# A change to a kernel

A Trainium2 kernel in raw Bass. Each change is traced through the code before it is run; then its result is given, and at the end why.

## The inputs

From the reference program:

~~~python
D_MODEL = 1024
BATCH = 1
SEQ = 256
DEPTH = 2
N_MIXERS = 2
D_FF = 2816
HG_HEADS = 8
HG_KEY = D_MODEL // HG_HEADS
HG_VAL = D_MODEL // HG_HEADS
HG_CHUNK = 64
FOX_HEADS = 16
FOX_HEAD_DIM = D_MODEL // FOX_HEADS
Q_BLOCK = 128
N_HG_LAYERS = (DEPTH + 1) // 2
N_FOX_LAYERS = DEPTH // 2
EPS = 1e-6
MASK_VALUE = -1e30
MIN_GATE = 1e-30
N_MEM = 256
N_MIXERS_2 = 3
HEAD_DIM = 64
MIX_HEADS = 12
MIX_WIDTH = MIX_HEADS * HEAD_DIM
XA_HEADS = 4
XA_WIDTH = XA_HEADS * HEAD_DIM
OUT_IN = MIX_WIDTH + XA_WIDTH
ROPE_THETA = 500000.0
ROT_DIM = HEAD_DIM // 4
LN_EPS = 1e-5
RMS_EPS = 1e-6
DEEPNORM_ALPHA = (2.0 * DEPTH) ** 0.25
DEEPNORM_BETA = (8.0 * DEPTH) ** -0.25
NSA_KV_HEADS = 4
NSA_GROUP = MIX_HEADS // NSA_KV_HEADS
NSA_KV_WIDTH = NSA_KV_HEADS * HEAD_DIM
CMP_LEN = 32
CMP_STRIDE = 16
CMP_HIDDEN = 128
SEL_BLOCK = 64
SEL_TOPK = 16
WINDOW = 512
NSA_QBLOCK = 32
NSA_IN = MIX_WIDTH + 6 * NSA_KV_WIDTH + 3 * MIX_HEADS + XA_WIDTH
MLA_Q_RANK = 256
MLA_KV_RANK = 128
def setup_inputs(seed=0):
    out = dict(first_inputs(seed))
    for name, value in second_inputs(seed + 1).items():
        if name != "x":
            out[name + "_2"] = value
    return out
def setup_inputs(seed=0):
    import zlib
    import numpy as np
    out = dict(_drawn_inputs(seed))
    spreads = {}
    factors = {'fox_q_norm_g': 6.041,
     'fox_k_norm_g': 5.54,
     'nsa_cmp_pe_2': 7.529,
     'mla_q_norm_2': 8.0,
     'mla_kv_norm_2': 8.0,
     'moe_b_grp_2': 8.0,
     'moe_b_exp_2': 8.0}
    for name, (base, spread) in spreads.items():
        noise = np.random.default_rng([zlib.crc32(name.encode()), seed]).standard_normal(out[name].shape)
        drawn = base * np.exp(spread * noise) if base else spread * noise
        out[name] = __import__('jax').numpy.asarray(drawn.astype(out[name].dtype))
    for name, factor in factors.items():
        out[name] = (out[name] * factor).astype(out[name].dtype)
    return out
~~~

## The kernel

This version passes the check below. Parts that the changes do not touch are left out, as marked.

~~~python
from contextlib import ExitStack
import numpy as np
import concourse.bass as bass
from concourse import mybir
F32 = mybir.dt.float32
F32R = mybir.dt.float32r
BF16 = mybir.dt.bfloat16
I32 = mybir.dt.int32
U32 = mybir.dt.uint32
ALU = mybir.AluOpType
ACT = mybir.ActivationFunctionType
X_AXIS = mybir.AxisListType.X
ds = bass.ds
P = 128
D = 1024
KD = D // P
T = 256
TT = T // P
FF = 2816
HG_H, HG_CHUNK = 8, 64
FOX_H, HD = 16, 64
# ... lines 22 to 25 left out
E_N, E_FF, G_N, E_G = 16, 512, 4, 4
# ... lines 27 to 31 left out
SLOTS = 3
# ... lines 33 to 37 left out
C_IDENT, C_ONES, C_EPS, C_LNEPS = 0, 128, 256, 257
# ... lines 39 to 51 left out
def constants():
    c = np.zeros((P, N_CONST), np.float32)
    i = np.arange(P)
    c[:, C_IDENT:C_IDENT + P] = np.eye(P)
    c[:, C_ONES:C_ONES + P] = 1.0
    for first, half, at in [(0, 8, C_ROTN), (64, 8, C_ROTN), (64, 16, C_ROTM)]:
# ... lines 58 to 63 left out
        seen = (np.arange(N_CMP)[None, :] * CMP_STRIDE + CMP_LEN - 1) <= (q * P + t)[:, None]
# ... lines 65 to 93 left out
    def wait(self, eng, n=None):
        eng.wait_ge(self.sem, self.n if n is None else n)
class Ring:
    def __init__(self, ctx, nc, slots):
        self.slots = slots
        self.full = [ctx.enter_context(nc.semaphore(f"slot_full_{s}")) for s in range(SLOTS)]
        self.free = [ctx.enter_context(nc.semaphore(f"slot_free_{s}")) for s in range(SLOTS)]
        self.targets, self.landed = [], [0] * SLOTS
    def plan(self, dmas):
        n = len(self.targets)
        self.landed[n % SLOTS] += 16 * dmas
        self.targets.append(self.landed[n % SLOTS])
        return n
    def slot(self, n):
        return self.slots[:, n % SLOTS, :]
    def wait_free(self, eng, n, turns=0):
        eng.wait_ge(self.free[n % SLOTS], n // SLOTS + 1 + turns)
    def wait_full(self, eng, n, more=0):
        eng.wait_ge(self.full[n % SLOTS], self.targets[n] + more)
class Banks:
    def __init__(self, ctx, nc, psum):
        self.psum = psum
        self.ready = [ctx.enter_context(nc.semaphore(f"bank_ready_{b}")) for b in range(4)]
        self.free = [ctx.enter_context(nc.semaphore(f"bank_free_{b}")) for b in range(4)]
# ... lines 118 to 128 left out
    def claim(self, pe, name):
        n = self.number[name]
        if n >= 4:
            pe.wait_ge(self.free[n % 4], n // 4)
# ... lines 133 to 138 left out
    def read(self, ins, name):
        ins.then_inc(self.free[self.number[name] % 4], 1)
    def release(self, eng, name):
        eng.sem_inc(self.free[self.number[name] % 4], 1)
    def wait_read(self, eng, name):
        n = self.number[name]
        eng.wait_ge(self.free[n % 4], n // 4 + 1)
R_NORM, R_LB, R_HGN, R_LNG, R_LNB, R_FQ, R_FK, R_MQ, R_MKV, N_ROWS = 0, 48, 56, 57, 89, 121, 122, 123, 125, 126
class Core:
    def __init__(self, ctx, nc, a):
        self.ctx, self.nc, self.a = ctx, nc, a
        f32 = lambda n, s, d=F32: ctx.enter_context(nc.sbuf_tensor(n, s, d))
        self.ring = Ring(ctx, nc, f32("weight_ring", [P, SLOTS, SLOT]))
# ... lines 152 to 171 left out
        with ExitStack() as split:
            split.enter_context(nc.sbuf_tensor("before_units", [P, ARENA + 4 * KD * T], F32))
# ... lines 174 to 185 left out
        self.std, self.rstd = f32("std", [P, T]), f32("rstd", [P, T])
# ... lines 187 to 212 left out
        self.moe = dict((n, s("moe_" + n)) for n in (
            "gu_used", "dn_used", "gu_hi", "dn_hi", "gu_lo", "dn_lo", "silu", "hidden", "turned", "ht_hi", "ht_lo",
            "gathered", "xs_hi", "xs_lo", "y_hi", "y_lo", "scattered", "added",
            "grouped", "shifted", "exped", "placed", "spread", "gates", "planned"))
# ... lines 217 to 220 left out
        self.ln_sq, self.ln_centred, self.ln_rstd, self.ln_scaled, self.ln_last = (
            s("ln_" + n) for n in ("sq", "centred", "rstd", "scaled", "last"))
# ... lines 223 to 230 left out
        self.wz, self.bf = f32("fox_w_z", [P, KD, FOX_H]), f32("fox_b_f", [FOX_H, 1])
        self.wz_split = f32("fox_w_z_split", [P, 2, KD, FOX_H], F32R)
# ... lines 233 to 236 left out
        self.act_seq, self.dve_seq, self.pool_seq = Counted(s("act_seq")), Counted(s("dve_seq")), Counted(s("pool_seq"))
    def small_loads(self):
        a = self.a
        loads = [
            (self.wz[:], a["fox_w_in"][0][:, 4 * D:4 * D + FOX_H].rearrange("(k p) n -> p k n", p=P)),
# ... lines 242 to 259 left out
    def const(self, at, n, p=P):
        return self.c[0:p, at:at + n]
    @property
    def ident(self):
        return self.const(C_IDENT, P)
    @property
    def ones(self):
        return self.const(C_ONES, P)
class Start:
# ... lines 269 to 276 left out
    def sp(self, eng):
# ... lines 278 to 280 left out
        eng.dma_start(xt, k.a["x"].rearrange("o (t p) d -> p (o t) d", p=P)).then_inc(r.full[self.fill % SLOTS], 16)
# ... lines 282 to 285 left out
        for at, n, src in [
            (R_NORM, 48, a["norm_g"].rearrange("l n (k p) -> (l n k) p", p=P)),
            (R_LB, 8, a["hg_lb_logits"].rearrange("l (k p) -> (l k) p", p=P)),
            (R_HGN, 1, a["hg_out_norm_g"]),
            (R_LNG, 32, a["ln_g_2"].rearrange("l n (k p) -> (l n k) p", p=P)),
            (R_LNB, 32, a["ln_b_2"].rearrange("l n (k p) -> (l n k) p", p=P)),
# ... lines 292 to 322 left out
    def dve(self, dve):
# ... lines 324 to 337 left out
        dve.sem_inc(k.ring.free[self.fill % SLOTS], 1)
class RmsNorm:
    def __init__(self, k, row):
# ... lines 341 to 343 left out
        self.std, self.rstd, self.eps_var = small[:, 0:T + TT], small[:, T + TT:2 * (T + TT)], small[:, 3 * T:4 * T]
        self.by_row = self.rstd[:, 0:T]
# ... lines 346 to 350 left out
    def by_column(self, t):
        return self.rstd[:, T + t:T + t + 1]
# ... lines 353 to 381 left out
    def act_std(self, act):
        k = self.k
        src = k.banks.wait(act, f"norm{self.i}")[:, 0:T + TT]
        k.banks.read(act.activation(self.std, src, ACT.Sqrt, bias=k.const(C_EPS, 1), scale=1.0 / D), f"norm{self.i}")
    def dve_root(self, dve):
        k = self.k
        k.banks.wait_read(dve, f"norm{self.i}")
        dve.reciprocal(self.rstd, self.std).then_inc(k.norm_rstd, 1)
        dve.wait_ge(k.norm_rstd, self.i + 1)
    def dve_eps(self, dve, heads_width):
        dve.scalar_tensor_tensor(out=self.eps_var[0:1], in0=self.std[0:1, 0:T], scalar=heads_width * EPS, in1=self.std[0:1, 0:T],
                                 op0=ALU.mult, op1=ALU.mult).then_inc(self.eps_ready, 1)
class Ffn:
    PARTS = 3
    following = mixer = None
    def __init__(self, k, steps, sources, row):
# ... lines 398 to 406 left out
        self.body = 2 * SLOTS
# ... lines 408 to 412 left out
    def sp(self, eng):
        k, r, half = self.k, self.k.ring, self.body // 2
        turns = (self.steps // 2) // half
        def load(f, i, more):
            n = self.fills[f]
            r.wait_free(eng, n, more)
            slot, full = r.slot(n), r.full[n % SLOTS]
# ... lines 420 to 428 left out
        with eng.Fori(0 if self.j0 else 1, turns) as i:
            for f in range(half):
                load(f, i, i * (half // SLOTS))
        for f in range(turns * half, self.steps // 2):
            load(f, 0, 0)
    def first_load(self, eng):
        k, r, n = self.k, self.k.ring, self.fills[0]
        r.wait_free(eng, n)
        slot, full = r.slot(n), r.full[n % SLOTS]
# ... lines 438 to 448 left out
    def act_first_gate(self, act):
        k = self.k
        act.wait_ge(k.first_gate, 16)
        act.sem_inc(k.ring.full[self.fills[0] % SLOTS], 16)
# ... lines 453 to 497 left out
    def dve_release(self, dve, j, base):
        if j % 2 == 1:
            dve.wait_ge(self.k.out_lo, base + 1)
            dve.sem_inc(self.k.ring.free[self.fills[j // 2] % SLOTS], 1)
    def dve_normed(self, dve, j, base):
        k, b = self.k, j % 2
        dve.wait_ge(k.gu_ready, base + 3)
        for part in range(2):
            dve.tensor_tensor(k.normed[:, part, b], self.ring_bank(b)[:, part * T:(part + 1) * T], k.rstd[:], ALU.mult).then_inc(k.gu_normed, 1)
# ... lines 507 to 530 left out
        k, at = self.k, (part * KD + kk) * P
# ... lines 532 to 654 left out
    def act_std(self, act):
        k = self.k
        act.wait_ge(k.norm_sum, self.ffn + 1)
        act.activation(k.std[:], self.ring_bank(2)[:, 0:T], ACT.Sqrt, bias=k.const(C_EPS, 1), scale=1.0 / D).then_inc(k.norm_std, 1)
# ... lines 659 to 682 left out
    def dve_root(self, dve):
        k = self.k
        dve.wait_ge(k.norm_std, self.ffn + 1)
        dve.reciprocal(k.rstd[:], k.std[:]).then_inc(k.norm_rstd, 1)
# ... lines 687 to 719 left out
    def dve_residual(self, dve):
# ... lines 721 to 727 left out
        dve.sem_inc(k.out_used, 1)
# ... lines 729 to 763 left out
class Mixer:
# ... lines 765 to 768 left out
        for at in range(0, len(blocks), per_fill):
# ... lines 770 to 773 left out
    def sp_blocks(self, eng, names=None):
        k, last = self.k, None
        for n, i, src in [self.block_fill[name] for name in names or self.block_fill]:
# ... lines 777 to 780 left out
            eng.dma_start(k.ring.slot(n)[:, i * 2048:i * 2048 + KD * width].rearrange("p (k n) -> p k n", k=KD),
                          src.rearrange("(k p) n -> p k n", p=P)).then_inc(k.ring.full[n % SLOTS], 16)
# ... lines 783 to 923 left out
    def release(self, eng, fill):
        eng.sem_inc(self.k.ring.free[fill % SLOTS], 1)
# ... lines 926 to 946 left out
    def sp_out(self, eng):
        k = self.k
        for half, n in enumerate(self.out_fills):
            k.ring.wait_free(eng, n)
            eng.dma_start(k.ring.slot(n)[:, 0:4096].rearrange("p (k n) -> p k n", k=KD),
                          self.w_out[:, half * 512:(half + 1) * 512].rearrange("(k p) n -> p k n", p=P)
                          ).then_inc(k.ring.full[n % SLOTS], 16)
# ... lines 954 to 986 left out
class Hgrn2(Mixer):
    STEPS, PER_STEP = 16, 2
    def __init__(self, k, norm):
# ... lines 990 to 1009 left out
        ar = k.arena
        part = lambda n: ar[:, n * 2048:(n + 1) * 2048].rearrange("p (h t) -> p h t", h=HG_H)
        self.q, self.kk, self.f, self.g = part(0), part(1), part(2), part(3)
        self.og, self.cross = part(0), ar[:, 2 * 2048:2 * 2048 + 1024].rearrange("p (h t) -> p h t", h=HG_H)
        self.score = ar[:, 4 * 2048:5 * 2048].rearrange("p (m t) -> p m t", m=16)
        self.v = ar[:, 6 * 2048:7 * 2048].rearrange("p (t d) -> p t d", t=TT)
        self.decay, at = [self.f], 5 * 2048
        for n in range(1, 7):
            width = T >> n
            self.decay.append(ar[:, at:at + HG_H * width].rearrange("p (h t) -> p h t", h=HG_H))
            at += HG_H * width
        self.root = k.std[0:HG_H]
        s = lambda n: k.s("hg_" + n)
        self.f_ready, self.scored, self.stepped, self.placed = s("f"), s("scored"), s("stepped"), s("placed")
        self.o_ready, self.o_sq, self.root_ready, self.cat_ready = s("o"), s("o_sq"), s("root"), s("cat")
        self.scaled, self.acted = s("scaled"), s("acted")
    def sp(self, eng):
        k = self.k
        self.sp_blocks(eng)
        for half, n in enumerate(self.v_fills):
            k.ring.wait_free(eng, n)
            eng.dma_start(k.ring.slot(n)[:, 0:4096].rearrange("p (k n) -> p k n", k=KD),
                          k.a["hg_w_in"][0][:, 2 * D + half * 512:2 * D + (half + 1) * 512].rearrange("(k p) n -> p k n", p=P)
                          ).then_inc(k.ring.full[n % SLOTS], 16)
# ... lines 1034 to 1066 left out
    def pe(self, pe):
# ... lines 1068 to 1099 left out
        for h in range(HG_H):
            v = [self.v[:, t, h * P:(h + 1) * P] for t in range(TT)]
            pe.matmul(k.acc[:, h, 0:P], v[0], self.score[:, 2 * h], start=True, stop=True)
            pe.matmul(k.acc[:, h, P:T], v[0], self.cross[:, h], start=True, stop=False)
            last = pe.matmul(k.acc[:, h, P:T], v[1], self.score[:, 2 * h + 1], start=False, stop=True)
            if h % 2:
                last.then_inc(self.o_ready, 1)
        out = b.claim(pe, "hg_n")[0:HG_H, 0:T]
        for h in range(HG_H):
            pe.wait_ge(self.o_sq, h // 2 + 1)
            last = pe.matmul(out, k.const(C_ROW + 7 - h, HG_H), k.sq[:, h], start=h == 0, stop=h == HG_H - 1)
        b.filled(last, "hg_n")
        for n in range(4):
            out = b.claim(pe, f"hg_r{n}")
            if n == 0:
# ... lines 1115 to 1122 stand in the diff
        k, b = self.k, self.k.banks
        act.wait_ge(k.const_ready, 16)
        self.act_head(act)
        for i, name in enumerate(self.names):
            part, n = name[3], int(name[4])
            inside = {"hg_z0": (11, 12, 13), "hg_z1": (13, 14, 15), "hg_z2": (16, 17, 17), "hg_z3": (19, 20, 20)}.get(name)
            self.act_pieces(act, inside[0] if inside else self.ahead(name))
            if part == "v":
                for t in range(TT):
                    src = b.wait(act, f"hg_v{n}{t}")
                    b.read(act.activation(self.v[:, t, n * 512:(n + 1) * 512], src, ACT.Copy, scale=self.norm.by_column(t)), f"hg_v{n}{t}")
# ... lines 1134 to 1155 left out
        src = b.wait(act, "hg_n")[0:HG_H, 0:T]
        b.read(act.activation(self.root, src, ACT.Sqrt, bias=k.const(C_EPS, 1, HG_H), scale=1.0 / P), "hg_n")
# ... lines 1158 to 1160 left out
    def dve_step(self, dve, i):
# ... lines 1162 to 1166 left out
        if level < 0:
            dve.tensor_tensor(self.q[:, hs], self.q[:, hs], self.f[:, hs], ALU.mult).then_inc(self.stepped, 1)
            eye = k.ident.unsqueeze(1).to_broadcast([P, 8, P])
# ... lines 1170 to 1173 left out
        if level < 6:
            flat = lambda t, a: t[:, hs].rearrange("p h t -> p (h t)").rearrange("p (b a l) -> p b a l", a=2, l=L)[:, :, a, :]
            decay = lambda a: (self.decay[level][:, hs].rearrange("p h t -> p (h t)").rearrange("p (b a) -> p b a", a=2)[:, :, a:a + 1]
                               .to_broadcast([P, 4 * nb, L]))
            keys, queries, ahead, behind = flat(self.kk, 0), flat(self.q, 1), decay(1), decay(0)
        else:
            keys, queries = self.kk[:, hs, 0:L], self.q[:, hs, T - L:T]
            ahead, behind = by[:, :, 0, 1:2].to_broadcast([P, 4, L]), by[:, :, 1, 0:1].to_broadcast([P, 4, L])
# ... lines 1182 to 1188 left out
        mask = k.const(C_LEVEL + level * P, P).bitcast(U32).rearrange("p (b a l) -> p b a l", a=2, l=L)[:, :, 1, :]
        to = self.score[:, ms].rearrange("p m (b a l) -> p m b a l", a=2, l=L)[:, :, :, 1, :]
        dve.wait_ge(self.placed, i - 1)
        dve.copy_predicated(to, mask.unsqueeze(1).to_broadcast([P, 8, nb // 2, L]),
                            src.rearrange("p m (b l) -> p m b l", l=L)).then_inc(self.placed, 1)
    def dve(self, dve):
# ... lines 1195 to 1211 left out
        def scale(part, n):
            name = f"hg_{part}{n}"
            src = b.wait(dve, name).rearrange("p (h t) -> p h t", h=2)
            rstd = self.norm.by_row.unsqueeze(1).to_broadcast([P, 2, T])
            i = 4 * "zqg".index(part) + n
            to = (self.g if part == "g" else self.q)[:, 2 * n:2 * n + 2]
            dve.tensor_tensor(to, src, rstd, ALU.mult).then_inc(self.scaled, 1)
# ... lines 1219 to 1258 left out
        dve.reciprocal(self.root, self.root).then_inc(self.root_ready, 1)
# ... lines 1260 to 1271 left out
class Attention(Mixer):
# ... lines 1273 to 1288 left out
    def causal_unit(self, head, queries, keys, values, scale, gate=None, first=True, bias=None):
# ... lines 1290 to 1293 left out
        return dict(head=head, scores=scores, n=(P, T), masks=[k.const(C_CAUSAL + 256, P), k.const(C_CAUSAL + 128, T)], scale=scale,
                    gate=gate, values=values, spans=(T, P), blocks=((0, T), (1, 0), (1, P)), first=first)
    def full_unit(self, head, queries, keys, values, scale):
        k = self.k
        return dict(head=head, scores=[[(queries[:, t * P:(t + 1) * P], keys)] for t in range(TT)], n=(T, T),
                    masks=[k.const(C_CAUSAL, T)] * TT, scale=scale, gate=None, values=values, spans=(T, T),
# ... lines 1300 to 1315 left out
        last = [None, None]
        for t, at, n in self.tiles(pair[0]):
# ... lines 1318 to 1346 left out
        at = 0
# ... lines 1348 to 1420 left out
    def dve_weight(self, dve, j):
# ... lines 1422 to 1432 left out
        for t, at, w in self.tiles(pair[0]):
            e = self.pr[j % self.DEEP][:, :, at:at + w]
            ins = dve.tensor_tensor(e, e, weight[:, t].unsqueeze(2).to_broadcast([P, 2, w]), ALU.mult)
# ... lines 1436 to 1444 left out
class Fox(Attention):
    def __init__(self, k, norm):
        self.k, self.norm = k, norm
        a, ar, b = k.a, k.arena, k.banks
# ... lines 1449 to 1458 left out
                b.plan("fox_z")
            if name == "fox_k1":
                norm.plan_bank()
            if name in ("fox_q1", "fox_g1"):
                b.plan(*[f"fox_b{'k' if name == 'fox_q1' else 'q'}{n}" for n in range(4)])
        for h, n in enumerate(self.v_fills):
            self.plan_rows([f"fox_v{h}0", f"fox_v{h}1"], n, k.ring.slot(n)[:, 0:4096].rearrange("p (k n) -> p k n", k=KD), 512)
        self.plan_out_pieces()
        self.names += ["fox_v00", "fox_v10"]
        part = lambda n: ar[:, n * 2048:(n + 1) * 2048].rearrange("p (h t) -> p h t", h=8)
        self.q, self.kk, self.g = part(0), part(1), part(2)
        self.bq, self.bk = k.bias_rows[:, 0], k.bias_rows[:, 1]
# ... lines 1471 to 1477 stand in the diff
        self.sq_ready, self.sq_used, self.root_ready, self.rroot_ready, self.spread_ready = (
            s("sq"), s("sq_used"), s("root"), s("rroot"), s("spread"))
        self.z_step, self.c_ready, self.bias_ready, self.bias_rows, self.cat_ready = s("z"), s("c"), s("bias"), s("bias_rows"), s("cat")
        self.raw_ready, self.normed, self.wz_ready, self.scaled = s("raw"), s("normed"), s("wz"), s("scaled")
        units = []
        for h in range(FOX_H):
            pair, half = divmod(h, 2)
            at = slice(half * HD, (half + 1) * HD)
            units.append(self.causal_unit(h, self.q[at, pair], self.kk[at, pair], [self.v[:, m, h * HD:(h + 1) * HD] for m in range(TT)],
                                          HD ** -0.5, bias=(self.bq[at, pair], self.bk[at, pair])))
        self.plan_units("fox", units, ar[:, 12288:14336])
    def sp(self, eng):
        k = self.k
        self.sp_blocks(eng)
        for half, n in enumerate(self.v_fills):
            k.ring.wait_free(eng, n)
            eng.dma_start(k.ring.slot(n)[:, 0:4096].rearrange("p (k n) -> p k n", k=KD),
                          k.a["fox_w_in"][0][:, 2 * D + half * 512:2 * D + (half + 1) * 512].rearrange("(k p) n -> p k n", p=P)
                          ).then_inc(k.ring.full[n % SLOTS], 16)
        eng.wait_ge(self.c_ready, 5)
        eng.wait_ge(self.bias_ready, 4)
        for half in range(2):
            for row, to, src in ((0, self.bq, self.c_hi), (1, self.bq, self.c_lo), (32, self.bk, self.n_hi), (33, self.bk, self.n_lo)):
                row += half * HD
                eng.dma_start(to[row:row + 1].bitcast(F32), src[half:FOX_H:2, :].bitcast(F32)).then_inc(self.bias_rows, 16)
        self.sp_out(eng)
    def pe(self, pe):
# ... lines 1505 to 1507 left out
        out = b.claim(pe, "fox_z")[0:FOX_H, 0:T]
# ... lines 1509 to 1517 left out
        for i, name in enumerate(self.names[:12]):
            if i >= 2:
                self.pe_columns(pe, name)
            if 1 <= i < 9:
                if i == 1:
                    continue
                kind, n = "kq"[(i - 1) // 4], (i - 1) % 4
                pe.wait_ge(self.sq_ready, i)
                for m in ((0, 1) if i == 2 else (n,)):
                    for j in (2 * m, 2 * m + 1):
                        last = pe.matmul(self.sums[kind], k.const(C_HEADS + 14 - 2 * j, FOX_H), k.sq[:, j], start=j == 0, stop=False,
                                         skip_group_check=True)
                    if n < 3:
                        last.then_inc(self.sq_used, 1)
                if n == 3:
                    pe.wait_ge(self.norm.eps_ready, 1)
                    pe.matmul(self.sums[kind], k.ones[0:1, 0:FOX_H], self.norm.eps_var[0:1], start=False, stop=True,
                              skip_group_check=True).then_inc(self.sq_used, 1)
            if name in ("fox_q1", "fox_g1"):
                kind = "k" if name == "fox_q1" else "q"
                pe.wait_ge(self.spread_ready, 1)
                pe.wait_ge(self.rroot_ready, 1 if kind == "k" else 2)
# ... lines 1540 to 1546 stand in the diff
            self.pe_rows(pe, [f"fox_v{half}0", f"fox_v{half}1"])
        b.wait_read(pe, "fox_v11")
        pe.wait_ge(self.normed, 8)
        pe.wait_ge(self.bias_ready, 4)
        pe.wait_ge(self.bias_rows, 128)
        self.pe_units(pe)
        self.pe_out(pe)
    def act(self, act):
        k, b = self.k, self.k.banks
        act.wait_ge(k.small_ready, k.small_all)
        act.activation(k.wz_split[:, 0], k.wz[:], ACT.Copy).then_inc(self.wz_ready, 1)
        self.act_head(act)
        def root(kind):
            act.wait_ge(self.sq_used, 4 if kind == "k" else 8)
            act.activation(self.roots[kind], self.sums[kind], ACT.Sqrt, scale=1.0 / HD).then_inc(self.root_ready, 1)
        for name in self.names:
# ... lines 1563 to 1571 left out
            if name == "fox_g0":
                root("q")
# ... lines 1574 to 1582 left out
            if name == "fox_q0":
                root("k")
# ... lines 1585 to 1589 left out
            if name == "fox_q2":
                act.wait_ge(self.z_step, 3)
                act.activation(self.ez, self.ez, ACT.Ln, bias=k.const(C_ONES, 1, FOX_H)).then_inc(self.z_step, 1)
        self.act_units(act)
        self.act_out(act)
    def dve(self, dve):
# ... lines 1596 to 1607 left out
        def norm(kind):
            to, row = (self.kk, R_FK) if kind == "k" else (self.q, R_FQ)
            for n in range(4):
                hs, name = slice(2 * n, 2 * n + 2), f"fox_b{kind}{n}"
# ... lines 1612 to 1614 left out
                dve.wait_ge(self.normed, n + 1 + (4 if kind == "q" else 0))
                b.release(dve, name)
        def rroot(kind):
            dve.wait_ge(self.root_ready, 1 if kind == "k" else 2)
            dve.reciprocal(self.roots[kind], self.roots[kind]).then_inc(self.rroot_ready, 1)
        src = b.wait(dve, "fox_z")[0:FOX_H, 0:T]
        seq.inc(dve.tensor_tensor(self.zb, src, self.norm.by_row[0:FOX_H], ALU.mult))
        seq.wait(dve)
        b.release(dve, "fox_z")
        dve.tensor_scalar(self.zb, self.zb, k.bf[0:FOX_H, 0:1], None, ALU.add).then_inc(self.z_step, 1)
        for name in self.names:
            self.dve_pieces(dve, self.ahead(name))
            if name[4] == "g":
                n = int(name[5])
                src = b.wait(dve, name).rearrange("p (h t) -> p h t", h=2)
                dve.tensor_tensor(self.g[:, 2 * n:2 * n + 2], src, self.norm.by_row.unsqueeze(1).to_broadcast([P, 2, T]),
# ... lines 1631 to 1637 left out
            if name == "fox_q3":
# ... lines 1639 to 1643 left out
                dve.tensor_tensor_scan(self.cc, k.const(C_CAUSAL, T, FOX_H), self.ez, 0.0, ALU.add, ALU.add).then_inc(self.c_ready, 1)
# ... lines 1645 to 1650 left out
                dve.tensor_scalar(self.n_lo, self.c_lo.bitcast(F32), -1.0, None, ALU.mult).then_inc(self.c_ready, 1)
        self.dve_units(dve)
        self.dve_out(dve)
    def dve_collect(self, dve, out, src, tiles):
        return dve.tensor_tensor(out, src, self.g[:, tiles], ALU.mult)
    def pool(self, pool):
        k, seq = self.k, self.k.pool_seq
        pool.wait_ge(k.x_ready, 4 * self.norm.turn)
        seq.inc(pool.memset(self.bq.bitcast(F32), 0.0))
        seq.inc(pool.memset(self.bk.bitcast(F32), 0.0))
        seq.wait(pool)
# ... lines 1662 to 1668 stand in the diff
    C2 = 2 * float(np.pi) - C1
    def __init__(self, k):
        self.k, self.turn = k, k.x_turns
        self.sined = k.s("rope_sined")
        self.angle, self.turns, self.half = (k.arena[:, n * 512:(n + 1) * 512].rearrange("p (r t) -> p r t", r=2) for n in range(3))
        self.reduced = k.s("rope_reduced")
    def act(self, act):
        k = self.k
        act.wait_ge(self.reduced, 1)
        act.activation(k.rope[:, 1], self.angle, ACT.Sin).then_inc(self.sined, 1)
        act.activation(self.half, self.angle, ACT.Sin, scale=0.5).then_inc(self.sined, 1)
    def dve(self, dve):
# ... lines 1681 to 1685 left out
        for r, col in ((0, C_INVN), (1, C_INVM)):
            seq.inc(dve.tensor_scalar(self.angle[:, r], self.turns[:, 0], k.const(col, 1), None, ALU.mult))
# ... lines 1688 to 1701 left out
        dve.tensor_scalar(k.rope[:, 0], self.half, -2.0, 1.0, ALU.mult, ALU.add).then_inc(k.rope_ready, 1)
class LayerNorm:
    def __init__(self, k, row, memory=None):
        self.k, self.row, self.i, self.memory = k, row, k.layer_norms, memory
        k.layer_norms += 1
        self.before = k.x_turns
        k.x_turns += 1
        self.moe, self.adds = None, 0
        k.banks.plan(f"ln_m{self.i}", f"ln_v{self.i}")
        if memory:
            memory.plan_turned()
            memory.plan_products()
# ... lines 1714 to 1719 stand in the diff
        k, b, i = self.k, self.k.banks, self.i
        out = b.claim(pe, f"ln_m{i}")[:, 0:T]
        if self.adds:
            pe.wait_ge(k.ln_added, self.adds)
            for kk in range(2):
                pe.matmul(out, k.ones, k.sq[:, kk], start=kk == 0, stop=False)
            pe.wait_ge(k.x_ready, 4 * self.before)
            for kk in (KD - 2, KD - 1):
                last = pe.matmul(out, k.ones, k.x[:, kk], start=False, stop=kk == KD - 1)
        else:
            for kk in range(KD):
                if kk % 2 == 0:
# ... lines 1732 to 1745 left out
    def act(self, act):
# ... lines 1747 to 1750 left out
        for c in range(4):
            act.wait_ge(k.ln_centred, 4 * i + c + 1)
            act.activation(k.sq[:, 2 * c:2 * c + 2], k.xn[:, 2 * c:2 * c + 2], ACT.Square).then_inc(k.ln_sq, 1)
        src = b.wait(act, f"ln_v{i}")[:, 0:T]
        b.read(act.activation(k.std[:], src, ACT.Sqrt, bias=k.const(C_LNEPS, 1), scale=1.0 / D), f"ln_v{i}")
# ... lines 1756 to 1776 left out
    def dve(self, dve):
# ... lines 1778 to 1780 left out
        total = b.wait(dve, f"ln_m{i}")[:, 0:T].unsqueeze(1).to_broadcast([P, 2, T])
        for c in range(4):
            cs = slice(2 * c, 2 * c + 2)
            dve.scalar_tensor_tensor(out=k.xn[:, cs], in0=total, scalar=-1.0 / D, in1=k.x[:, cs],
                                     op0=ALU.mult, op1=ALU.add).then_inc(k.ln_centred, 1)
        dve.wait_ge(k.ln_centred, 4 * i + 4)
# ... lines 1787 to 1790 left out
        dve.reciprocal(k.rstd[:], k.std[:]).then_inc(k.ln_rstd, 1)
        dve.wait_ge(k.ln_rstd, i + 1)
        for c in range(4):
            cs = slice(2 * c, 2 * c + 2)
            dve.tensor_tensor(k.xn[:, cs], k.xn[:, cs], k.rstd[:].unsqueeze(1).to_broadcast([P, 2, T]), ALU.mult).then_inc(k.ln_scaled, 1)
# ... lines 1796 to 1801 left out
        dve.sem_inc(k.x_ready, 1)
        dve.wait_ge(k.x_ready, 4 * self.before + 4)
class MemoryRows:
# ... lines 1805 to 1813 left out
    def sp(self, eng):
        k, n = self.k, self.fill
        k.ring.wait_free(eng, n)
        slot, full = k.ring.slot(n), k.ring.full[n % SLOTS]
# ... lines 1818 to 1850 left out
    def act_products(self, act):
# ... lines 1852 to 1855 left out
        act.sem_inc(k.ring.free[self.fill % SLOTS], 1)
class Memory(Attention):
# ... lines 1858 to 1870 left out
    def dve_rotate(self, dve, name, raw, out, cos, sin, shape):
        k, b, seq = self.k, self.k.banks, self.k.dve_seq
        wide = lambda t: t.unsqueeze(1).to_broadcast(list(shape))
# ... lines 1874 to 1880 left out
class Nsa(Memory):
    def __init__(self, k):
        self.k, self.rope = k, Rope(k)
        a, ar, b = k.a, k.arena, k.banks
# ... lines 1885 to 1887 left out
        cut = lambda at, p, *s: ar[:p, at:at + int(np.prod(s))].rearrange(
# ... lines 1889 to 1896 left out
        self.kcmp_pairs = ar[:, 5824:5952].rearrange("p (h e n) -> p h e n", h=4, e=2)
        self.gate_t = ar[0:36, 5568:5824]
# ... lines 1899 to 1901 left out
        self.gates, self.pe_bias = cut(8448, P, 2, 36), ar[:, 8520:8522]
        self.cmax, self.csum = cut(8528, P, TT, NSA_H), cut(8552, P, TT, NSA_H)
        heads = lambda at, p, n, m: ar[:p, at:at + n * m].rearrange("p (h n) -> p h n", h=n)
        self.vc_low, self.vc_high = heads(3584, P, 8, HD), heads(4096, HD, 4, HD)
        self.pc = ar[:, 4352:4864].rearrange("p (t h n) -> p t h n", t=TT, n=16)
        self.pc_t, self.hid_v = ar[:, 4864:5376], heads(5376, P, NSA_H, 16)
        self.first, self.then = ("kc", "vc", "ks", "kw", "vs", "vw"), ("q0", "q1", "q2", "gt", "xq")
# ... lines 1909 to 1949 left out
        self.plan_units("nsa", units + self.memory_units(), ar[:, 10240:12288])
    def sp(self, eng):
# ... lines 1952 to 1956 left out
        eng.dma_start(k.ring.slot(n)[:, 0:4096].rearrange("p (v l n) -> p v l n", v=2, l=16),
                      k.a["nsa_cmp_w1_2"][0].rearrange("v (l p) n -> p v l n", p=P)).then_inc(k.ring.full[n % SLOTS], 16)
# ... lines 1959 to 1971 left out
    def pe(self, pe):
# ... lines 1973 to 1989 left out
        def compressed():
# ... lines 1991 to 1999 left out
            spread = self.hid_v.rearrange("p h n -> p (h n)")
            pe.matmul(out[:, 0:HD], spread[:, 0:P], k.cmp_w2[:, 1], start=True, stop=True)
            last = pe.matmul(out[0:HD, HD:2 * HD], spread[:, P:P + HD], k.cmp_w2[:, 1], start=True, stop=True)
# ... lines 2003 to 2014 left out
        self.pe_rotate(pe, "nsa_kcmp", flat(self.kcmp_raw), k.const(C_ROTN, P), (P, 4 * N_CMP))
# ... lines 2016 to 2065 left out
    def rotate(self, pe, i):
        k = self.k
        raw = self.raw[i % 3].rearrange("p m t -> p (m t)")
        self.pe_rotate(pe, "nsa_" + self.rotated[i], raw, k.const(C_ROTN, P), (P, 2 * T))
# ... lines 2070 to 2077 left out
        two = lambda t: t.rearrange("p (m t) -> p m t", m=2)
# ... lines 2079 to 2120 left out
    def dve(self, dve):
# ... lines 2122 to 2126 left out
        after = dict(zip(("kw", "q0", "q1", "q2", "gt"), enumerate(self.rotated)))
        for job in ("kc", "vc", "ks", "kw", "vs0", "vw0", "q0", "q1", "q2", "gt", "xq"):
# ... lines 2129 to 2136 left out
            if job == "q2":
                src = b.wait(dve, "nsa_vcmp")
                for at, p, to in ((0, P, self.vc_low), (HD, HD, self.vc_high)):
                    n = to.shape[1]
                    dve.tensor_tensor(to, src[0:p, at:at + HD].unsqueeze(1).to_broadcast([p, n, HD]),
                                      k.const(C_ROWHEAD, n, p).unsqueeze(2).to_broadcast([p, n, HD]), ALU.mult).then_inc(self.vc_ready, 1)
# ... lines 2143 to 2148 left out
    def dve_keys(self, dve, cos, sin):
        b, seq, ends = self.k.banks, self.k.dve_seq, slice(CMP_LEN - 1, T, CMP_STRIDE)
        wide = lambda t: t[:, ends].unsqueeze(1).to_broadcast([P, 4, N_CMP])
# ... lines 2152 to 2159 left out
    def dve_compressed(self, dve):
        k, b, seq = self.k, self.k.banks, self.k.dve_seq
        pc, shape = self.pc[:, :, 0:NSA_H, 0:N_CMP], [P, TT, NSA_H, N_CMP]
        mask = lambda at: k.const(at, TT * N_CMP).rearrange("p (t n) -> p t n", t=TT).unsqueeze(2).to_broadcast(shape)
        col = lambda c: c.unsqueeze(3).to_broadcast(shape)
# ... lines 2165 to 2170 left out
        for t in range(TT):
            add = k.const(C_CMPADD + t * N_CMP, N_CMP).unsqueeze(1).to_broadcast([P, NSA_H, N_CMP])
# ... lines 2173 to 2207 left out
class Mla(Memory):
    def __init__(self, k, memory):
        self.k = k
        a, ar, b = k.a, k.arena, k.banks
        cut = lambda at, p, *s: ar[:p, at:at + int(np.prod(s))].rearrange("p (a b) -> p a b", a=s[0])
        self.q, self.kk, self.v = cut(0, P, MLA_H, T), cut(3072, P, MLA_H, T), cut(6144, P, TT, MLA_H * HD)
        self.cq, self.ckv = cut(7680, P, 2, T), ar[:, 8192:8192 + T]
        self.kr_raw, self.kr = cut(8448, MLA_K, 1, T), cut(8704, MLA_K, 1, T)
        self.raw = [cut(8960 + n * 512, MLA_K, 2, T) for n in range(3)]
        self.std = cut(10496, P, 2, T)
# ... lines 2218 to 2233 left out
        self.sq_ready, self.std_ready, self.rstd_ready = s("sq"), s("std"), s("rstd")
# ... lines 2235 to 2240 left out
        self.plan_units("mla", units + self.memory_units(), ar[:, 7680:9728])
    def sp(self, eng):
        k, r, a = self.k, self.k.ring, self.k.a
        r.wait_free(eng, self.in_fill)
        eng.dma_start(r.slot(self.in_fill)[:, 0:KD * 672].rearrange("p (k n) -> p k n", k=KD),
                      a["mla_w_in_2"][0].rearrange("(k p) n -> p k n", p=P)).then_inc(r.full[self.in_fill % SLOTS], 16)
        r.wait_free(eng, self.up_fill)
        slot, full = r.slot(self.up_fill), r.full[self.up_fill % SLOTS]
# ... lines 2249 to 2296 left out
    def act(self, act):
# ... lines 2298 to 2311 left out
        act.activation(self.std[:, 0], src[:, 0:T], ACT.Sqrt, bias=k.const(C_EPS, 1), scale=1.0 / 256).then_inc(self.std_ready, 1)
        act.activation(self.std[:, 1], src[:, T:2 * T], ACT.Sqrt, bias=k.const(C_EPS, 1), scale=1.0 / P).then_inc(self.std_ready, 1)
# ... lines 2314 to 2329 left out
    def dve(self, dve):
# ... lines 2331 to 2336 left out
        for out, src, row, std in ((self.cq[:, 0], cq[:, 0:T], R_MQ, 0), (self.cq[:, 1], cq[:, T:2 * T], R_MQ + 1, 0),
                                   (self.ckv, ckv[:, 0:T], R_MKV, 1)):
            if row != R_MQ + 1:
                dve.reciprocal(self.std[:, std], self.std[:, std]).then_inc(self.rstd_ready, 1)
                dve.wait_ge(self.rstd_ready, std + 1)
            dve.scalar_tensor_tensor(out=out, in0=src, scalar=k.param[:, row:row + 1], in1=self.std[:, std],
# ... lines 2343 to 2348 left out
        dve.sem_inc(self.kr_ready, 1)
# ... lines 2350 to 2353 left out
    def pool(self, pool):
        pool.wait_ge(self.kr_ready, 1)
        pool.tensor_copy(self.kk[HD:MLA_K], self.kr[HD:MLA_K].to_broadcast([MLA_ROPE, MLA_H, T])).then_inc(self.kr_placed, 1)
class Moe:
    GROUPS, SLOTS_N, STEPS, TURN, PAIRS = G_N, G_N + 1, 2 * E_G, 2 * E_G + 1, G_N // 2 + 1
    def __init__(self, k, layer, norm):
# ... lines 2360 to 2364 left out
        self.landed = [16 * sum(dmas[r::SLOTS]) for r in range(SLOTS)]
        assert self.TURN % SLOTS == 0
# ... lines 2367 to 2393 left out
    def load(self, eng, base, group, i):
# ... lines 2395 to 2397 left out
        for f in range(self.TURN):
            n = self.fills[base + f]
            slot, full = r.slot(n), r.full[n % SLOTS]
            r.wait_free(eng, n, i * (self.TURN // SLOTS))
# ... lines 2402 to 2411 left out
                eng.dma_start(slot[:, 0:4096].rearrange("p (j n) -> p j n", j=4),
                              down[expert(f - 2), :, :].rearrange("o (j q) n -> q (o j) n", q=P)).then_inc(full, 16)
    def sp(self, eng):
        k, r = self.k, self.k.ring
        with eng.Fori(0, self.GROUPS) as i:
            self.load(eng, 0, i, i)
        count = self.load_plan(eng)
        group = eng.value_load(k.plan[0:1, 1:2], min_val=0, max_val=G_N - 1)
        at = self.GROUPS * self.TURN
        with eng.If(count > self.GROUPS):
            self.load(eng, at, group, 0)
# ... lines 2423 to 2428 stand in the diff
        self.k.ring.wait_full(eng, self.fills[f], i * self.landed[f % SLOTS])
    def load_plan(self, eng):
        k = self.k
        eng.wait_ge(self.sem["planned"], self.layer + 1)
        return eng.value_load(k.plan[0:1, 0:1], min_val=self.GROUPS, max_val=self.SLOTS_N)
    def slots(self, eng, count, work, last_work, skip):
        last = self.GROUPS
        for i in range(last):
            work(eng, i, i // 2, i % 2)
        with eng.If(count > last):
            last_work(eng)
# ... lines 2440 to 2442 left out
        last = self.GROUPS
# ... lines 2444 to 2466 left out
    def pe(self, pe):
# ... lines 2468 to 2482 left out
        both = self.group.rearrange("p t n -> p (t n)")
        pe.matmul(out[:, 0:8], k.const(C_BEFORE, P), both, start=True, stop=False, skip_group_check=True)
# ... lines 2485 to 2491 left out
        pe.wait_ge(sem["spread"], 2 * self.layer + 2)
# ... lines 2493 to 2519 left out
        at = self.at(slot * P, P)
# ... lines 2521 to 2558 left out
    def down_home(self, d, j, last=False):
# ... lines 2560 to 2616 left out
        after = closing + 1 if self.ahead(closing) else closing
# ... lines 2618 to 2630 left out
    def pe_skip(self, pe, i):
        sem = self.sem
        pe.wait_ge(sem["scattered"], 4 * (self.pair0 + self.PAIRS - 1))
        for n, by in (("gu_used", 32), ("dn_used", 16), ("turned", 4), ("gathered", 2), ("scattered", 4)):
            pe.sem_inc(sem[n], by)
# ... lines 2636 to 2672 left out
        at = 2 * (d % 2) + j
# ... lines 2674 to 2678 left out
    def act_down(self, act, d, j, n, last=False):
# ... lines 2680 to 2715 left out
    def act_slot(self, act, i, pair, half):
        k, end = self.k, self.STEPS - 1
        if i == 0:
            act.activation(k.table[:], k.const(C_ONES, 1), ACT.Silu)
# ... lines 2720 to 2751 left out
    def act_skip(self, act, i):
# ... lines 2753 to 2755 left out
        for n, by in (("gu_hi", 32), ("dn_hi", 16), ("silu", 4), ("ht_hi", 4), ("xs_hi", 2), ("y_hi", 2)):
            act.sem_inc(sem[n], by)
# ... lines 2758 to 2768 left out
    def dve_route(self, dve):
# ... lines 2770 to 2773 left out
        def first_of(of, top, onehot):
            do(dve.tensor_tensor(self.first, of, wide(top), ALU.is_equal))
            do(dve.tensor_tensor(self.first, self.first, k.const(C_FIRST, 4).unsqueeze(1).to_broadcast([P, TT, 4]), ALU.mult))
            do(dve.tensor_reduce(self.cols[7], self.first, X_AXIS, ALU.max))
            return dve.tensor_tensor(onehot, self.first, wide(self.cols[7]), ALU.is_equal)
        top, total, top_e, two, both = self.cols[0:5]
        wide = lambda t: t.to_broadcast([P, TT, 4])
        dve.memset(self.pos, 0.0)
        src = b.wait(dve, name + "lg")[:, 0:40].rearrange("p (t n) -> p t n", t=2)
        do(dve.tensor_tensor(self.logits, src, k.b_route[:, self.layer].unsqueeze(1).to_broadcast([P, TT, 20]), ALU.add))
# ... lines 2784 to 2790 left out
        do(dve.tensor_tensor(self.picked, experts, self.group.unsqueeze(3).to_broadcast([P, TT, 4, 4]), ALU.mult))
# ... lines 2792 to 2797 left out
        for t in range(TT):
            dve.tensor_scalar(self.place[:, t, 0:P], k.const(C_IOTA, P), self.pos[:, t, 0:1], None, ALU.is_equal).then_inc(sem["placed"], 1)
        do(dve.tensor_reduce(self.cols[6], self.pos[:, :, 0:4], X_AXIS, ALU.add))
        do(dve.tensor_scalar(self.pos[:, :, 4:5], self.cols[6], -float(P), None, ALU.add))
        for t in range(TT):
            dve.tensor_tensor(self.place[:, t, P:6 * P].rearrange("p (i n) -> p i n", n=P),
                              k.const(C_IOTA, P).unsqueeze(1).to_broadcast([P, 5, P]),
                              self.pos[:, t, 1:6].unsqueeze(2).to_broadcast([P, 5, P]), ALU.is_equal).then_inc(sem["spread"], 1)
        do(dve.scalar_tensor_tensor(out=self.over, in0=src[0:1, 8:12], scalar=float(P), in1=k.const(C_LAST, 4, 1),
# ... lines 2807 to 2836 left out
    def dve_down(self, dve, d, j, n, last=False):
# ... lines 2838 to 2851 left out
    def dve_release(self, dve, f):
        dve.sem_inc(self.k.ring.free[self.fills[f] % SLOTS], 1)
# ... lines 2854 to 2919 left out
    def dve_added(self, dve, pair, ends):
        k, sem = self.k, self.sem
        for c in range(4):
            cs = slice(2 * c, 2 * c + 2)
            dve.wait_ge(sem["scattered"], pair * 4 + (4 * self.pair0 + c + 1))
            dve.wait_ge(sem["added"], pair * 4 + (4 * self.pair0 + c + 1))
            dve.scalar_tensor_tensor(out=k.x[:, cs], in0=k.x[:, cs], scalar=1.0 if pair else ALPHA,
                                     in1=self.scatter_bank(c).rearrange("p (k t) -> p k t", t=T),
                                     op0=ALU.mult, op1=ALU.add).then_inc(k.x_ready if ends else sem["added"], 1)
        if ends:
            dve.wait_ge(k.x_ready, 4 * self.turn + 4)
            dve.sem_inc(sem["added"], 4)
    def dve_skip(self, dve, i):
# ... lines 2933 to 2940 stand in the diff
    a = k.a
    made = []
    order = [
        lambda: Ffn(k, FF // P, swiglu_sources(a, 0, 0), 0),
        lambda: Hgrn2(k, RmsNorm(k, 1)),
        lambda: Ffn(k, FF // P, swiglu_sources(a, 0, 1), 2),
        lambda: Ffn(k, FF // P, swiglu_sources(a, 1, 0), 3),
        lambda: Fox(k, RmsNorm(k, 4)),
        lambda: Ffn(k, FF // P, swiglu_sources(a, 1, 1), 5),
        lambda: Nsa(k),
        lambda: LayerNorm(k, 0),
        lambda: Moe(k, 0, made[-1]),
# ... lines 2953 to 2974 left out
def build(nc, a, stages=99):
    with ExitStack() as ctx:
# ... lines 2977 to 2994 left out
        def _(dve):
            for sem in k.ring.free:
                dve.sem_inc(sem, 1)
            dve.sem_inc(k.gu_ready, 2)
            dve.sem_inc(k.out_used, 2)
            dve.sem_inc(k.h_ready, 2)
            dve.sem_inc(k.piece_used, PIECES)
            for name, free in (("gu_used", 4), ("dn_used", 2), ("hidden", 2), ("turned", 2), ("ht_lo", 2), ("added", 4)):
                dve.sem_inc(k.moe[name], free)
# ... lines 3004 to 3019 left out
def kernel(**inputs):
# ... lines 3021 to 3025 left out
    a = {n[3:]: nc.dram_tensor(n, v.shape, mybir.dt.from_np(v.dtype), kind="ExternalInput").ap()
         for n, v in arrays.items()}
    a["out"] = nc.dram_tensor("out_x", (1, T, D), F32, kind="ExternalOutput").ap()
    build(nc, a)
    return run_bass_kernel_spmd(nc, [arrays], core_ids=[0]).results[0]["out_x"]
~~~

## The check

Each version is built for the chip and then run in the instruction-level simulator with its race detector on. The run must end, and the outputs must be finite and agree with the reference within bounds. A version can fail by a data race, a semaphore race, a deadlock, NaN or inf, wrong values, a read of memory that it has not written, or a refusal by the build. The simulator fills memory that was never written with NaN and refuses most reads of bytes that still belong to an earlier tile.

## Change 1, to the kernel above

~~~diff
--- before.py
+++ after.py
@@ -1115,8 +1115,8 @@
                 k.keep_busy(pe, out, 10)
                 pe.wait_ge(self.root_ready, 1)
             for h in (2 * n, 2 * n + 1):
-                last = pe.matmul(out[:, (h % 2) * T:(h % 2 + 1) * T], k.c[0:HG_H, C_IDENT + h:C_IDENT + h + 1].to_broadcast([HG_H, P]),
-                                 self.root, start=True, stop=True)
+                last = pe.matmul(out[:, (h % 2) * T:(h % 2 + 1) * T], k.c[:, C_IDENT + h:C_IDENT + h + 1].to_broadcast([P, P]),
+                                 k.std[:], start=True, stop=True)
             b.filled(last, f"hg_r{n}")
         self.pe_out(pe)
     def act(self, act):
@@ -1471,7 +1471,7 @@
         self.v = ar[:, 3 * 2048:4 * 2048].rearrange("p (t d) -> p t d", t=TT)
         self.zb, self.ez, self.cc = (ar[0:FOX_H, 12288 + n * T:12288 + (n + 1) * T] for n in range(3))
         self.c_hi, self.c_lo, self.n_lo, self.n_hi = (k.c_split[0:FOX_H, n] for n in range(4))
-        self.spread = ar[0:FOX_H, 13312:14336]
+        self.spread, self.root_rows = ar[:, 13312:14336], {"k": k.std[:], "q": k.rstd[:]}
         self.roots = {"k": k.std[0:FOX_H], "q": k.rstd[0:FOX_H]}
         self.sums = {"k": k.psum[0:FOX_H, 0, 0:T], "q": k.psum[0:FOX_H, 1, 0:T]}
         s = lambda n: k.s("fox_" + n)
@@ -1540,7 +1540,7 @@
                 for n in range(4):
                     out = b.claim(pe, f"fox_b{kind}{n}")
                     for j in (2 * n, 2 * n + 1):
-                        last = pe.matmul(out[:, (j % 2) * T:(j % 2 + 1) * T], self.spread[:, j * P:(j + 1) * P], self.roots[kind],
+                        last = pe.matmul(out[:, (j % 2) * T:(j % 2 + 1) * T], self.spread[:, j * P:(j + 1) * P], self.root_rows[kind],
                                          start=True, stop=True)
                     b.filled(last, f"fox_b{kind}{n}")
         for half in range(2):
@@ -1662,7 +1662,7 @@
         for half in range(2):
             pool.memset(self.bq[half * HD + 32:half * HD + 34].bitcast(F32), 1.0).then_inc(self.bias_ready, 1)
             pool.memset(self.bk[half * HD:half * HD + 2].bitcast(F32), 1.0).then_inc(self.bias_ready, 1)
-        heads = k.const(C_IDENT, FOX_H, FOX_H).unsqueeze(2).to_broadcast([FOX_H, FOX_H, HD])
+        heads = k.const(C_IDENT, FOX_H).unsqueeze(2).to_broadcast([P, FOX_H, HD])
         pool.tensor_copy(self.spread.rearrange("p (h n) -> p h n", h=FOX_H), heads).then_inc(self.spread_ready, 1)
 class Rope:
     C1, MAGIC = 6.28125, 12582912.0
@@ -1714,6 +1714,7 @@
     def sp(self, eng):
         if self.memory:
             self.memory.sp(eng)
+            eng.wait_ge(self.k.ln_centred, 4 * self.i + 1)
     def pool(self, pool):
         pass
     def pe(self, pe):
@@ -2423,6 +2424,7 @@
         with eng.If(count <= self.GROUPS):
             for s in range(SLOTS):
                 n = self.fills[at - SLOTS + s]
+                eng.sem_inc(r.free[n % SLOTS], self.TURN // SLOTS)
                 r.wait_full(eng, n)
                 eng.sem_inc(r.full[n % SLOTS], self.landed[s])
     def wait_full(self, eng, f, i):
@@ -2933,8 +2935,6 @@
         k, sem = self.k, self.sem
         for n, by in (("gu_lo", 32), ("dn_lo", 16), ("hidden", 4), ("ht_lo", 4), ("xs_lo", 2), ("y_lo", 2), ("added", 4)):
             dve.sem_inc(sem[n], by)
-        for free in k.ring.free:
-            dve.sem_inc(free, self.TURN // SLOTS)
     def pool(self, pool):
         pass
 def make_stages(k, stages):
~~~

### Trace

1. The hunks in order.
- Hgrn2.pe: the `hg_r{n}` matmuls contract over 128 partitions instead of 8; stationary `k.c[:, C_IDENT + h]` broadcast to [P, P], moving `k.std[:]`.
- Fox.__init__: `self.spread` grows from 16 to 128 partitions of `ar[.., 13312:14336]`; new `root_rows` names all of `k.std` and `k.rstd`.
- Fox.pe: the `fox_b{kind}{n}` matmuls read `root_rows[kind]`.
- Fox.pool: `heads` and the copy into `spread` cover 128 partitions.
- LayerNorm.sp: a new wait on `ln_centred` at `4 * self.i + 1` after the memory load.
- Moe.sp, branch `count <= GROUPS`: SP raises `r.free[n % SLOTS]` by `TURN // SLOTS` = 9 // 3 = 3, before `r.wait_full`.
- Moe.dve_skip: the DVE's increments of the three `ring.free` semaphores are removed.

2. Hgrn2 values. Column h of the identity has one 1, at row h, so each output row is `std[h]` plus 0 times rows other than h. Are rows 8 to 127 of `k.std` written and finite? `Ffn.act_std` writes `k.std[:]` over all partitions as `Sqrt(sum/D + eps)`, and an Ffn stands first in `order`. Those rows hold finite positive numbers, so the zeros contribute 0. Shapes: K = 128, M = 128, N = 256 fp32, half a bank, as legal as the narrower form.

3. Hgrn2 order. Is the read of rows 8 to 127 ordered after their last writer? The chain is ACT's `act_std`, later ACT's `act.activation(self.root, ...)` with `b.read(..., "hg_n")`, DVE's `reciprocal(self.root, self.root).then_inc(self.root_ready, 1)`, then `pe.wait_ge(self.root_ready, 1)`. The Ffn's own `dve.wait_ge(k.norm_std, self.ffn + 1)` confirms completion of that write earlier on the same DVE queue. The next writer is the following Ffn's `act_std`, behind `act.wait_ge(k.norm_sum, self.ffn + 1)`; it already overwrote rows 0 to 7 that these same matmuls read, so its wait covers the same instructions. Closed by `root_ready` and `norm_sum`.

4. Fox roots. `k.std` rows 16 to 127 come from Ffn 2's `act_std`, `k.rstd` rows from `dve.reciprocal(k.rstd[:], k.std[:])`; both finite, since std is at least sqrt(1e-6). The matmuls follow `pe.wait_ge(self.rroot_ready, 1 or 2)`, raised by DVE after its Ffn work. RmsNorm keeps its own `small` buffers, so it does not touch these rows.

5. Fox spread. `k.const(C_IDENT, 16)` gives [128, 16]; broadcast [128, 16, 64] fills 1024 columns, 13312 to 14336. Rows 16 and up are zeros. GpSimd reads and writes SBUF only. Could rows 16 to 127 still be in use? `pool.wait_ge(k.x_ready, 4 * self.norm.turn)` precedes the copy, as it did for rows 0 to 15. The range also lies inside the units' `ar[:, 12288:14336]`, used after `pe.wait_ge(self.normed, 8)`, which follows the spread matmuls. Whether an Ffn keeps data in only the upper rows there is in left-out lines.

6. LayerNorm.sp. For `i`, DVE raises `ln_centred` to 4i+1 at c = 0, after `b.wait(dve, f"ln_m{i}")`. That needs PE's sum of `k.x`, from the previous stage, whose loads SP issued earlier. No printed line makes it depend on a later SP instruction, so no cycle. The wait delays SP's next loads until DVE is inside that LayerNorm; it applies only `if self.memory`.

7. Ring counts. Each `free` starts at 1. Fill n waits `free >= n // 3 + 1`, and the release of fill n-3 takes the count from n//3 to n//3 + 1. Let F be the Moe's first fill number; `at` = 4 × 9 = 36. The loop loads fills F to F+35 with waits rising by 3 per trip. Fills F+36 to F+44 belong to the optional fifth slot. Take F = 3q for the arithmetic: fill F+33 waits for q+12, its release gives q+13, the skip must add 3 to give q+16, and the next stage's fill F+45 waits for q+16. The total is unchanged by the move.

8. Is the skip branch taken? `count` is 4 or 5, and the fifth slot appears tied to `self.over`, a comparison of group counts with 128. With 256 tokens over 4 groups the mean is 64. The factor 8 on `moe_b_grp_2` skews this; the base spread is not printed, so a count of 4 in at least one of two layers is likely but not certain.

9. Timing of the new increment. `load_plan` waits only for `planned`, which follows routing and is early. SP reaches the branch straight after issuing fill F+35, which needed the release of F+32. At that time F+33, F+34, F+35 are loading or just landed, unreleased. For s = 0, `free` stands at q+12 and SP adds 3, giving q+15, then waits for fill F+33 to land. `r.wait_full` orders SP after the DMA only, not after `dve_release`. Before the change all these increments came from the DVE queue, releases first and `dve_skip` after.

10. Does a load start early? Fill F+45 waits for q+16. After SP's increment the count is q+15, and the DVE's release of F+33 makes q+16. The other order gives q+13, then q+16. Both increments are needed either way, so the slot is not overwritten while read. No data race from the next stage's wait.

11. Can any wait be met by different increments? The only waiter printed is SP through `wait_free`. Waits up to q+12 are passed by SP before it issues the increment, in its own sequencer order. No wait lies at q+13 to q+15 in the skip branch, since those three loads per slot are skipped. The wait at q+16 equals the sum of every increment possible so far: the next release on that slot, of F+45, needs the load that this wait guards. So the set of increments that meets it is fixed, though their order is free. For s = 1 and 2 the same holds, with the increment coming after the previous slot's `wait_full`.

12. A neighbour remains: `eng.sem_inc(r.full[...], self.landed[s])` follows `r.wait_full(eng, n)` unchanged. Its order against PE's waits on `full` is as before. Other waiters on `free`: the loads of the stages after the Moe use `wait_free` with later fill numbers; an engine issuing such a load early waits for q+16 or more, again the full sum. Removed with the DVE lines: no waits, only three increments.

13. If `count` is 5, neither skip path runs and `self.load(eng, at, group, 0)` waits q+13, q+14, q+15 on DVE releases alone.

14. Weighing. No certain fault shows. The widened matmuls read rows that earlier Ffns wrote with finite values. The riskiest new access is SP's unordered +3 on `ring.free` beside the DVE's release of fills F+33 to F+35; it is closed by `eng.wait_ge(self.free[n % SLOTS], n // SLOTS + 1 + turns)`, whose next threshold needs both. A semaphore race report there ranks first among possible faults, a data race on the upper rows of `spread` second. The forecast is a pass.

Verdict before the run: it passes the check (chance of passing: 66 in 100).

### Result

The version failed with a data race.

~~~text
RaceCondition: Serialization hazard (Pool instruction with Q7 core 0 writing SBUF partitions 32-47 then Pool instruction with Q7 core 2 writing SBUF partitions 32-47): the earlier instruction is Pool instruction #21 and engine Pool is only synchronized with Pool instructions through #20 when the current instruction issues; two Q7 cores both reading, or both writing, the same 16 SBUF partitions at the same time can corrupt data and hang the Pool engine (seen on trn2 hardware). Make the Pool engine wait for the earlier instruction's completion before it issues the current one.
Earlier instruction:
I-8517 :  PL Memset wait:S[pool_seq]>=2 out=[dt.float32@bias_rows_set+131072:[[4096, 2], [1, 2048]]] mode=Const constant=1065353216  update:S[fox_bias]++1
Current instruction:
I-8521 :  PL TensorCopy out=[dt.float32@arena_set+13312:[[17408, 128], [1, 1024]]] in=[dt.float32@consts_set:[[2557, 128], [1, 16], [0, 64]]]  update:S[fox_spread]++1
~~~

## Trying a fix

The message sets Pool instruction #21, I-8517, against I-8521. I-8517 writes two partitions of `bias_rows_set` from 131072 / 4096 = 32: it is the first `self.bq[half * HD + 32:half * HD + 34]` memset. Q7 cores are counted from the operand's start partition, so core 0 serves partition 32. I-8521 is the copy into `self.spread`, now 128 partitions from 0, where core 2 serves 32-47. `seq.wait(pool)` covers only the two zero memsets; nothing awaits the four memsets of ones. The `heads` and `self.spread` lines set it off: with 16 partitions the copy used core 0 alone. The memsets starting at 64 and 96 meet cores 4 and 6 likewise. The copy therefore needs completion of all four, which `bias_ready` at 4 supplies while keeping the wide copy.

~~~diff
--- before.py
+++ after.py
@@ -1663,4 +1663,5 @@
             pool.memset(self.bq[half * HD + 32:half * HD + 34].bitcast(F32), 1.0).then_inc(self.bias_ready, 1)
             pool.memset(self.bk[half * HD:half * HD + 2].bitcast(F32), 1.0).then_inc(self.bias_ready, 1)
+        pool.wait_ge(self.bias_ready, 4)
         heads = k.const(C_IDENT, FOX_H).unsqueeze(2).to_broadcast([P, FOX_H, HD])
         pool.tensor_copy(self.spread.rearrange("p (h n) -> p h n", h=FOX_H), heads).then_inc(self.spread_ready, 1)
~~~

The four memsets each raise `bias_ready` by 1 and wait for nothing after them, so the new wait for 4 ends and orders the copy after every memset. The wait adds no increment and no space, and PE and SP already use the same threshold. What remains is a fault the first one hid: a race on rows 16 to 127 of `spread` against left-out users of the arena, or the increments SP now makes on `ring.free`. Neither looks likely. Chance of passing: 84 in 100.

The patched version passed the check.

The run confirms that the wait for 4 closes the reported hazard and that no other fault was found; the patched version was not run on a chip. "nothing awaits the four memsets of ones" holds only for Pool: PE and SP both wait for `bias_ready` at 4. "needs completion of all four" is too wide: the memset at partition 0 shares core 0 with the copy. It is a cure that gives up only the copy's overlap with the memsets.

## Why change 1 failed

The rule comes from the message: two Pool instructions in which different Q7 cores both write, or both read, the same 16 partitions need a completion wait between them, even for different tensors.

Before the change the copy covered partitions 0-15 on core 0 alone. The memset at partition 0 ran on core 0 too, and the other three lay outside those partitions.

The Trainium skill, "GPSIMD Engine Reference", agrees that consecutive Pool instructions are no barrier between cores. The message reports that the hazard can corrupt data and hang the engine on trn2.

The trace in hindsight. Step 5 reached the instruction and asked only about other users of the bytes: "Could rows 16 to 127 still be in use? `pool.wait_ge(k.x_ready, 4 * self.norm.turn)` precedes the copy, as it did for rows 0 to 15." It never looked at the copy's neighbours on the Pool queue, although the diff context prints memsets directly above the copy and no wait between.

Step 14's "No certain fault shows" is false: the printed memsets and the widened copy are enough to show the hazard. It ranked "a data race on the upper rows of `spread`" second, but for shared arena bytes; the earlier write goes to `bias_rows`. Its first suspect, SP's +3 on `ring.free`, is still in the patched version and was not reported; whether the skip branch ran is not shown. The ring counts q+12 and q+16 recount correctly. Step 9's "`free` stands at q+12" can be q+13 if fill F+33 is already released.

To carry over. When a change widens or moves the partitions of a GpSimd instruction, list the partitions read and those written by every Pool instruction that no completion wait separates from it, before or after it, in any tensor. Count each one's Q7 cores from its operand's start partition. Where different cores of two instructions both read, or both write, the same 16 partitions, the later instruction needs a wait for the earlier one's completion or an explicit drain of Pool between them.
